# A change to a kernel

A Trainium2 kernel in raw Bass. Each change is traced through the code before it is run; then its result is given, and at the end why.

## The inputs

From the reference program:

~~~python
D_MODEL = 1024
BATCH = 1
SEQ = 256
DEPTH = 1
GRID_W = 64
CTX_LEN = 256
A_HEADS = 8
A_HEAD_DIM = 64
D_A = A_HEADS * A_HEAD_DIM
LORA_W = 64
LORA_A = 64
LORA_G = 128
B_HEADS = 8
B_HEAD_DIM = 64
D_B = B_HEADS * B_HEAD_DIM
WIN_H = 8
WIN_W = 16
N_EXPERTS = 16
N_GROUPS = 4
EXPERTS_PER_GROUP = N_EXPERTS // N_GROUPS
TOP_K = 2
D_EXPERT = 512
RMS_EPS = 1e-6
GN_EPS = 64e-5
IN_SPLITS = (D_A, D_A, D_A, 2 * LORA_W, 2 * LORA_A, LORA_G, D_B, D_B, D_B, D_MODEL, D_MODEL)
IN_COLS = sum(IN_SPLITS)
IN_OFFSETS = tuple(int(o) for o in np.cumsum(IN_SPLITS)[:-1])
DEPTH_2 = 2
HEAD_DIM = 64
Q_BLOCK = 128
MIX_W = 256
N_BRANCH = 4
SB_HEADS = 4
NSA_HEADS = 4
NSA_GATES = 3
CMP_LEN = 32
CMP_STRIDE = 16
SEL_LEN = 64
SEL_TOPK = 16
WINDOW = 512
RET_HEADS = 4
RET_CHUNK = 128
GLA_HEADS = 4
GLA_DK = 32
GLA_DV = 64
GLA_LOWRANK = 16
GLA_TAU = 16.0
GLA_CHUNK = 64
PEER_HEADS = 8
N_KEYS = 128
N_EXPERTS_2 = N_KEYS * N_KEYS
PEER_TOPK = 16
PEER_QDIM = 256
PEER_BLOCK = 128
LN_EPS = 1e-5
def setup_inputs(seed=0):
    out = dict(first_inputs(seed))
    for name, value in second_inputs(seed + 1).items():
        if name != "x":
            out[name + "_2"] = value
    return out
def setup_inputs(seed=0):
    import zlib
    import numpy as np
    out = dict(_drawn_inputs(seed))
    spreads = {}
    factors = {'rw_w_lora_b': 4.612,
     'rw_k_a': 3.291,
     'rw_ln_g': 3.457,
     'rw_ln_b': 5.805,
     'na_q_g': 6.798,
     'na_k_g': 8.0,
     'na_rpb': 3.301,
     'nsa_cmp_pos_2': 5.32,
     'ret_gn_g_2': 26.851,
     'ret_gn_b_2': 25.591,
     'gla_w_alpha_2': 4.84,
     'gla_b_alpha_2': 8.0,
     'gla_norm_g_2': 24.931,
     'nsa_cmp_wk_2': 3.187}
    for name, (base, spread) in spreads.items():
        noise = np.random.default_rng([zlib.crc32(name.encode()), seed]).standard_normal(out[name].shape)
        drawn = base * np.exp(spread * noise) if base else spread * noise
        out[name] = jnp.asarray(drawn.astype(out[name].dtype))
    for name, factor in factors.items():
        out[name] = (out[name] * factor).astype(out[name].dtype)
    return out
~~~

## The kernel

This version passes the check below. Parts that the changes do not touch are left out, as marked.

~~~python
from contextlib import ExitStack
import numpy as np
import concourse.bass as bass
from concourse import mybir
F32 = mybir.dt.float32
F32R = mybir.dt.float32r
U32 = mybir.dt.uint32
I32 = mybir.dt.int32
ALU = mybir.AluOpType
ACT = mybir.ActivationFunctionType
AX = mybir.AxisListType.X
P = 128
D = 1024
KT = D // P
SEQ = 256
CTX = 256
ALL = CTX + SEQ
TT = SEQ // P
TILE = 2048
RING = 6
COLUMNS = (slice(0, TILE // 2), slice(TILE // 2, TILE))
NH = 8
HD = 64
# ... lines 24 to 32 left out
class Stage:
    def __init__(self, nc, name):
        self.nc, self.name, self.sems, self.count = nc, name, {}, {}
    def __getitem__(self, what):
        if what not in self.sems:
            self.sems[what] = self.nc.alloc_semaphore(f"{self.name}_{what}")
# ... lines 39 to 43 left out
    def link(self, eng, ins, what):
        ins.then_inc(self[what], 1)
        self.count[what] += 1
        eng.wait_ge(self[what], self.count[what])
# ... lines 48 to 50 left out
class Core:
    def __init__(self, nc, ctx):
        self.nc, self.ctx = nc, ctx
        self.bank = [ctx.enter_context(nc.psum_tensor(f"bank{i}", [P, 512], F32)) for i in range(8)]
        self.ring = ctx.enter_context(nc.sbuf_tensor("ring", [P, RING, TILE], F32))
    def keep(self, name, shape, dt=F32):
        return self.ctx.enter_context(self.nc.sbuf_tensor(name, shape, dt))
# ... lines 58 to 87 left out
    S = Stage(nc, name)
# ... lines 89 to 95 left out
def product(pe, out, terms):
    for n, (lhsT, rhs) in enumerate(terms):
        ins = pe.matmul(out, lhsT, rhs, start=(n == 0), stop=(n == len(terms) - 1))
    return ins
# ... lines 100 to 111 left out
    S = Stage(C.nc, name)
# ... lines 113 to 122 left out
def linear(C, name, tiles, jobs, kt=KT, extra=None, pairs=(), ahead=(), lead=None, loaded=0, ring=RING, beside=None):
    nc = C.nc
    S = Stage(nc, name)
    by = []
    for j, job in enumerate(jobs):
# ... lines 128 to 140 left out
        _, _, cols, turned, _, _, n, _, _, _ = jobs[j]
# ... lines 142 to 242 left out
def norm(C, name, rows, eps, centred=False, ahead=()):
    nc = C.nc
    S = Stage(nc, name)
    n = rows[0][4]
    with ExitStack() as local:
        work = local.enter_context(nc.sbuf_tensor(name + "_work", [P, KT, n], F32))
        cent = local.enter_context(nc.sbuf_tensor(name + "_cent", [P, KT, n], F32)) if centred else None
        mean = local.enter_context(nc.sbuf_tensor(name + "_mean", [P, n], F32))
        rstd = local.enter_context(nc.sbuf_tensor(name + "_rstd", [P, n], F32))
# ... lines 252 to 309 left out
MOD_REST = 16
# ... lines 311 to 314 left out
    S = Stage(nc, "opening")
    early = 4
    ones = C.sq["ones"]
# ... lines 318 to 320 left out
        rstd = local.enter_context(nc.sbuf_tensor("x_rstd", [P, ALL], F32))
# ... lines 322 to 409 left out
    S = Stage(nc, "heads")
    bank = C.bank
    kk = W["kk"]
    with ExitStack() as local:
        sb = lambda name, shape: local.enter_context(nc.sbuf_tensor(name, shape, F32))
        sq = sb("head_sq", [P, 10, 512])
# ... lines 416 to 498 left out
def delta(C, Z, W, B):
# ... lines 500 to 504 left out
    CC = 2
    bank = C.bank
# ... lines 507 to 521 left out
    V, yT = Z["v"], W["y"]
# ... lines 523 to 535 left out
    with nc.Block() as block:
        @block.tensor
        def _(pe):
# ... lines 539 to 569 left out
            for step in range(STEPS):
# ... lines 571 to 573 left out
                for d in range(2):
# ... lines 575 to 580 left out
                    for q in range(2):
# ... lines 582 to 587 left out
                        for p in range(2 * q, 2 * q + 2):
                            for n, src in enumerate((bb, kn)):
                                for i, c in quads:
# ... lines 591 to 593 left out
                                    if latent:
                                        pe.matmul(out.rearrange("p (a t) -> p a t", a=2), src[half(i), d, p, half(c)],
                                                  query, start=True, stop=True)
# ... lines 597 to 753 left out
        def _(act):
# ... lines 755 to 759 left out
            def gains(n):
                S = stages[n]
                for d in range(2):
# ... lines 763 to 765 left out
                    for p in range(PAIRS):
                        ins = act.activation(W["a"][:, d, p, :], rate_bank(n, d)[:, p * P:(p + 1) * P], ACT.Sigmoid,
                                             bias=C.v["a0"][:, 4 * d + p:4 * d + p + 1])
                    ins.then_inc(S["a"], 1)
            def decays(n):
                S = stages[n]
                for d in range(2):
# ... lines 773 to 775 left out
                    for dst, scale in ((ein, 1.0), (eneg, -1.0)):
                        act.activation(dst[:, d, :, :].rearrange("p a c -> p (a c)"), bank[4 + d][:, :], ACT.Exp,
                                       scale=scale).then_inc(S["decays"], 1)
# ... lines 779 to 781 left out
            for step in range(STEPS):
# ... lines 783 to 812 left out
                for b in range(4):
                    act.wait_ge(S["solved"], b + 1)
                    act.activation(NT[:, 4 * b:4 * b + 4, :], bank[b][:, :].rearrange("p (u t) -> p u t", u=4), ACT.Copy,
                                   scale=-1.0).then_inc(S["nt"], 1)
# ... lines 817 to 828 left out
        def _(dve):
# ... lines 830 to 842 left out
            def operands(n, d):
                S = stages[n]
                parts = lambda a: a.rearrange("p a (c t) -> p a c t", c=CC)
                query, key, grown = parts(qr[:, d, :, 0:P]), parts(W["kk"][:, :, tok(n, d)]), parts(ein[:, d, :, :])
# ... lines 847 to 872 left out
            for step in range(STEPS):
# ... lines 874 to 878 left out
                def tails(d):
                    decay = whole(d).unsqueeze(3).broadcast_to([P, PAIRS, CC, CH])
                    parts = lambda a: a[:, d, :, :].rearrange("p a (c t) -> p a c t", c=CC)
# ... lines 882 to 964 left out
def head_norm(C, name, src, dst, eps, gain, shift, centred, nt=PAIRS, cols=SEQ):
    nc = C.nc
    S = Stage(nc, name)
    half = nt * cols // 512
    with ExitStack() as local:
        work = local.enter_context(nc.sbuf_tensor(name + "_w", [P, nt * cols], F32))
        root = local.enter_context(nc.sbuf_tensor(name + "_r", [P, nt * cols], F32))
        s2 = src[:, :, :].rearrange("p a c -> p (a c)")
        d2 = dst[:, :, :].rearrange("p a c -> p (a c)")
        with nc.Block() as block:
# ... lines 975 to 985 left out
            def _(act):
# ... lines 987 to 991 left out
                for i in range(half):
                    act.wait_ge(S["square_sum"], i + 1)
                    act.activation(root[:, i * 512:(i + 1) * 512], C.bank[4 + i][:, :], ACT.Sqrt, scale=1.0 / HD,
                                   bias=C.eps[eps]).then_inc(S["root"], 1)
# ... lines 996 to 1019 left out
def close(C, A, Z, y, ya, yb, gates, xT, mod):
    nc = C.nc
    S = Stage(nc, "close")
    bank = C.bank
# ... lines 1024 to 1026 left out
    rk, vT, sq = Z["q"], Z["kb"][:, 0:2, :], Z["kb"][:, 2:4, :]
    vT2 = vT.rearrange("p a (b c) -> p (a b) c", b=2)
    with ExitStack() as local:
        sb = lambda name, shape, dt=F32: local.enter_context(nc.sbuf_tensor(name, shape, dt))
        gb = sb("g_lora", [P, NH * HD])
        pick, back, root = sb("y_pick", [P, 12, ROWS1]), sb("y_back", [NH, PAIRS, P]), sb("y_root", [NH, SEQ])
# ... lines 1033 to 1206 left out
def na_attention(C, A, Z, qn, kn, yb):
    nc = C.nc
    S = Stage(nc, "na")
    units = [(h, t) for h in range(NH) for t in range(TT)]
    N = len(units)
    scale = HD ** -0.5
    with ExitStack() as local:
        sb = lambda name, shape: local.enter_context(nc.sbuf_tensor(name, shape, F32))
        bias = sb("na_bias", [P, 3, SEQ])
# ... lines 1216 to 1220 left out
        with nc.Block() as block:
# ... lines 1222 to 1235 left out
            def _(pe):
                def scores(n):
                    h, t = units[n]
                    r, p = slice(HD * (h % 2), HD * (h % 2) + HD), h // 2
                    if n >= 2:
                        pe.wait_ge(S["biased"], n - 1)
                    pe.matmul(C.bank[n % 2][:, :], qn[r, p, t * P:(t + 1) * P], kn[r, p, :],
                              start=True, stop=True).then_inc(S["scores"], 1)
# ... lines 1244 to 1269 left out
            def _(act):
                def exp(n):
                    act.wait_ge(S["max"], n + 1)
                    act.activation(sc[:, n % 3, :], sc[:, n % 3, :], ACT.Exp, bias=mx[:, n:n + 1],
                                   accum_out=rs[:, n:n + 1]).then_inc(S["exp"], 1)
# ... lines 1275 to 1314 left out
def moe(C, A, h2, xT, mod):
    nc = C.nc
    S = Stage(nc, "moe")
# ... lines 1318 to 1338 left out
    with ExitStack() as local:
        sb = lambda name, shape, dt=F32: local.enter_context(nc.sbuf_tensor(name, shape, dt))
# ... lines 1341 to 1374 left out
        sums = lambda s, c: C.bank[4 + 2 * (s % 2) + c]
        with nc.Block() as block:
# ... lines 1377 to 1575 left out
            def _(dve):
# ... lines 1577 to 1611 left out
                spread = lambda a: flat8(a).unsqueeze(2).broadcast_to([P, TT * 4, 4])
# ... lines 1613 to 1691 left out
def first_block(C, A, xT, consts):
    nc = C.nc
    with ExitStack() as outer:
        sb = lambda name, shape: outer.enter_context(nc.sbuf_tensor(name, shape, F32))
# ... lines 1696 to 1705 left out
        with ExitStack() as mid:
# ... lines 1707 to 1711 left out
            with ExitStack() as local:
# ... lines 1713 to 1717 left out
                sums = local.enter_context(nc.sbuf_tensor("mod_sums", [P, 2 * MOD_REST], F32))
# ... lines 1719 to 1721 left out
                def lead_high(S, act):
                    for k in range(KT):
                        for c, gain, q in sides:
                            ins = act.activation(h[0][:, k, c], xn[:, k, c], ACT.Identity, scale=gain[:, k:k + 1],
                                                 bias=mod[:, k:k + 1, q])
# ... lines 1727 to 1758 left out
                        S.link(dve, dve.tensor_tensor(mod[:, a:, 0], sums[:, :], M["bias"][:, a:], ALU.add), "mod")
# ... lines 1760 to 1784 left out
            with ExitStack() as local:
                sl = lambda name, shape: local.enter_context(nc.sbuf_tensor(name, shape, F32))
                W = {"kk": C.ring[:, 5, :].rearrange("p (a c) -> p a c", a=PAIRS),
# ... lines 1788 to 1823 left out
TOPK = 16
PH = 8
KEYS = 128
DN_ALPHA = 4.0 ** 0.25
TILES2 = 29
MIX_AHEAD = 3
# ... lines 1830 to 1832 left out
def mixers(C, A, l_, v2, V, xT, mg, o, spare):
    nc = C.nc
    S = Stage(nc, "mix")
    GATES = 13
    TS = MIX_AHEAD
    JOBS = 2 * TILES2
    STRAIGHT = (2, 5, 8, 11)
    scale = HD ** -0.5
# ... lines 1841 to 1845 left out
    bank = C.bank
# ... lines 1847 to 1850 left out
    with ExitStack() as local:
        sb = lambda name, shape, dt=F32: local.enter_context(nc.sbuf_tensor("x_" + name, shape, dt))
        Z = {n: sb(n, [P, 2, SEQ]) for n in ("sq", "sk", "sv", "rq", "rk", "rv", "rg", "gv", "gr", "nq", "nk", "nvx")}
# ... lines 1854 to 1889 left out
        work = {2: Z["rq"], 3: Z["rk"]}
        root = {2: Z["rv"], 3: Z["gv"]}
        by = ["av"[j % 2] for j in range(JOBS)]
# ... lines 1893 to 1909 left out
        with nc.Block() as block:
# ... lines 1911 to 1938 left out
            def _(pe):
# ... lines 1940 to 2081 left out
                def scores(n):
                    t, h = units[n]
                    if n:
                        pe.wait_ge(S["biased"], n)
                    else:
                        pe.wait_ge(S["cmp_pT"], 2)
                        pe.wait_ge(S["doubled"], 32)
                    for b in range(2):
                        ins = pe.matmul(bank[5][:, b * SEQ:(b + 1) * SEQ], Z["nq"][rows(h), h // 2, t * P:(t + 1) * P],
                                        Z["nk"][rows(h), b, :], start=True, stop=True)
                    ins.then_inc(S["scores"], 1)
# ... lines 2093 to 2135 left out
            def _(act):
# ... lines 2137 to 2243 left out
                def exp(n):
                    act.wait_ge(S["max"], n + 1)
                    for b in range(2):
                        part = sc[:, n % 2, b * SEQ:(b + 1) * SEQ]
                        ins = act.activation(part, part, ACT.Exp, bias=mx[:, n, b:b + 1], accum_out=rs[:, n, b:b + 1])
                    ins.then_inc(S["exp"], 1)
# ... lines 2250 to 2284 left out
            def _(dve):
# ... lines 2286 to 2291 left out
                def take(j):
                    n, q = j // 2, j % 2
                    dve.wait_ge(S["job"], j + 1)
# ... lines 2295 to 2306 left out
                def first():
# ... lines 2308 to 2315 left out
                    for q in range(2):
                        for h in (2 * q, 2 * q + 1):
                            dve.wait_ge(S["sums"], h + 1)
                            S.link(dve, dve.tensor_tensor(z[:, h, :], z[:, h, :], bank[3 + h % 2][:, :], ALU.add), "added")
# ... lines 2320 to 2372 left out
                    dve.scalar_tensor_tensor(out=flat(branch[2]), in0=bank[3][:, :], scalar=-1.0 / HD, in1=flat(branch[2]),
                                             op0=ALU.mult, op1=ALU.add).then_inc(S["centred"], 1)
# ... lines 2375 to 2377 left out
                    for n, (i, gain) in enumerate(((3, V["gla_g"]), (2, V["gn_g"]))):
                        dve.wait_ge(S["root"], n + 1)
# ... lines 2380 to 2391 left out
                def second():
# ... lines 2393 to 2409 left out
                    dve.tensor_tensor(pc[:, :, :], pc[:, :, :], wide(cm[:, :]), ALU.subtract).then_inc(S["cmp_s"], 1)
# ... lines 2411 to 2426 left out
                def begin(n):
                    dve.wait_ge(S["scores"], n + 1)
# ... lines 2429 to 2436 left out
                def normalise(n):
                    t, h = units[n]
                    dve.wait_ge(S["exp"], n + 1)
                    L(dve.reciprocal(rs[:, n, :], rs[:, n, :]))
                    L(dve.tensor_tensor(rs[:, n, :], rs[:, n, :], ng[:, t, 3 * h + 1:3 * h + 3], ALU.mult))
                    for b in range(2):
                        part = sc[:, n % 2, b * SEQ:(b + 1) * SEQ]
                        dve.tensor_scalar(part, part, rs[:, n, b:b + 1], None, ALU.mult).then_inc(S["probs"], 1)
# ... lines 2445 to 2468 left out
def merge(C, A, l_, V, xT, mg, o):
    nc = C.nc
    S = Stage(nc, "merge")
    NB = 4
    PAIR = KT // 2
    bank = C.bank
# ... lines 2475 to 2477 left out
    work = mg[:, 0:KT, :]
    mean, rstd = mg[:, KT, :], mg[:, KT + 1, :]
    with ExitStack() as local:
        sb = lambda name, shape: local.enter_context(nc.sbuf_tensor(name, shape, F32R))
        mh = sb("merged_halves", [P, 2, KT, SEQ])
        w2 = sb("merge_weights", [P, 4, 2, TILE // 2])
        with nc.Block() as block:
            @block.sync
            def _(sp):
                for n in range(BRANCH_AHEAD, NB):
                    sp.dma_start(branch_tile(C, n), A["w_branch"][l_ * 4 + n, :, :]).then_inc(S[f"loaded{n}"], 16)
                for n in range(NB, 2 * NB):
                    if n >= RING:
                        sp.wait_ge(S["pair"], PAIR * (n - RING + 1))
                    sp.dma_start(branch_tile(C, n), A["w_out2"][l_ * 4 + n - NB, :, :]).then_inc(S[f"loaded{n}"], 16)
                sp.wait_ge(S["low"], 2 * NB)
                for n in range(WQ_AHEAD):
                    sp.dma_start(query_tile(C, n), A["peer_wq"][l_ * 8 + n, :, :]).then_inc(S["ahead"], 16)
                sp.wait_ge(S["ahead"], 16 * WQ_AHEAD)
            @block.tensor
            def _(pe):
                for i in range(NB):
                    for b in range(PAIR):
                        if i:
                            pe.wait_ge(S["gated"], PAIR * (i - 1) + b + 1)
                        if i >= BRANCH_AHEAD:
                            pe.wait_ge(S[f"loaded{i}"], 16)
# ... lines 2505 to 2509 left out
                def column_sum(m):
                    pe.wait_ge(S["x"], m + 1)
                    ins = pe.matmul(bank[4][:, 0:SEQ], C.sq["ones"], xT[:, m, :], start=(m == 0), stop=(m == KT - 1))
                    return ins
                for m in range(KT):
# ... lines 2515 to 2525 left out
                    ins.then_inc(S["job"], 1)
                    if m:
                        column_sum(m - 1)
                column_sum(KT - 1).then_inc(S["sum"], 1)
                for k in range(KT):
                    if k % 2 == 0:
                        pe.wait_ge(S["squares"], k // 2 + 1)
                    ins = pe.matmul(bank[5][:, 0:SEQ], C.sq["ones"], work[:, k, :], start=(k == 0), stop=(k == KT - 1))
                ins.then_inc(S["square_sum"], 1)
            @block.scalar
            def _(act):
                def high(p):
                    n = NB + p // 2
                    if p % 2 == 0:
                        act.wait_ge(S[f"loaded{n}"], 16)
                    if p >= 4:
                        act.wait_ge(S["job"], p - 3)
                    act.activation(w2[:, p % 4, 0, :], branch_tile(C, n)[:, COLUMNS[p % 2]], ACT.Copy).then_inc(S["high"], 1)
# ... lines 2544 to 2550 left out
                act.wait_ge(S["sum"], 1)
                act.activation(mean, bank[4][:, 0:SEQ], ACT.Copy, scale=1.0 / D).then_inc(S["mean"], 1)
                for b in range(PAIR):
                    act.wait_ge(S["centred"], b + 1)
                    act.activation(two(work, 2 * b), two(xT, 2 * b), ACT.Square).then_inc(S["squares"], 1)
                act.wait_ge(S["square_sum"], 1)
                act.activation(rstd, bank[5][:, 0:SEQ], ACT.Sqrt, scale=1.0 / D, bias=C.eps[2]).then_inc(S["root"], 1)
                for k in range(KT):
                    act.wait_ge(S["scaled"], k + 1)
# ... lines 2560 to 2562 left out
            def _(dve):
                def low(p):
                    dve.wait_ge(S["high"], p + 1)
                    dve.tensor_tensor(w2[:, p % 4, 1, :], branch_tile(C, NB + p // 2)[:, COLUMNS[p % 2]],
                                      w2[:, p % 4, 0, :].bitcast(F32), ALU.subtract).then_inc(S["low"], 1)
# ... lines 2568 to 2570 left out
                def total(i, b):
                    dve.wait_ge(S["gated"], PAIR * i + b + 1)
                    if i > 1:
                        dve.wait_ge(S["added"], PAIR * (i - 2) + b + 1)
                    dve.tensor_tensor(gate(i, b), gate(i, b), gate(i - 1, b), ALU.add)\
                       .then_inc(S["merged" if i == 3 else "added"], 1)
                def merged_low(b):
                    dve.wait_ge(S["merged_high"], b + 1)
                    dve.tensor_tensor(two(mh[:, 1, :, :], 2 * b), merged(b), two(mh[:, 0, :, :], 2 * b).bitcast(F32),
                                      ALU.subtract).then_inc(S["merged_low"], 1)
# ... lines 2581 to 2596 left out
                for m in range(KT):
                    if m + 4 < KT:
                        low(m + 4)
                    dve.wait_ge(S["job"], m + 1)
                    dve.scalar_tensor_tensor(out=xT[:, m, :], in0=xT[:, m, :], scalar=DN_ALPHA, in1=bank[m % 4][:, 0:SEQ],
                                             op0=ALU.mult, op1=ALU.add).then_inc(S["x"], 1)
                dve.wait_ge(S["mean"], 1)
                for b in range(PAIR):
                    x = xT[:, 2 * b:2 * b + 2, :]
                    dve.tensor_tensor(x, x, mean.unsqueeze(1).broadcast_to([P, 2, SEQ]), ALU.subtract)\
                       .then_inc(S["centred"], 1)
                dve.wait_ge(S["root"], 1)
                S.link(dve, dve.reciprocal(rstd, rstd), "inverse")
                for k in range(KT):
                    dve.wait_ge(S["squares"], k // 2 + 1)
                    dve.scalar_tensor_tensor(out=xT[:, k, :], in0=xT[:, k, :], scalar=V["ln1_g"][:, k:k + 1], in1=rstd,
                                             op0=ALU.mult, op1=ALU.mult).then_inc(S["scaled"], 1)
        S.close()
WQ_SLOT = 3
WQ_AHEAD = 3
def query_tile(C, n):
    return C.ring[:, WQ_SLOT + n % WQ_AHEAD, :]
def peer(C, A, l_, x1, spare, V):
    nc = C.nc
    S = Stage(nc, "peer")
    U = TT * PH
# ... lines 2623 to 2650 stand in the diff
        diag = sb("peer_diag", [P, 2, GK, P])
        top = sb("peer_top", [P, 2, TOPK])
        ti = sb("peer_ti", [P, 2, TOPK], U32)
        tf = sb("peer_tf", [P, 2, TOPK])
        cand = sb("peer_cand", [P, TOPK * TOPK])
        spot = sb("peer_spot", [P, TOPK * TOPK])
        bi = sb("peer_bi", [P, TOPK], U32)
        part = sb("peer_part", [P, 2, TOPK], U32)
        pf = sb("peer_pf", [P, 2, TOPK])
        iota = sb("peer_iota", [P, TOPK])
        gate = sb("peer_gate", [P, U, TOPK])
        chosen = sb("peer_chosen", [P, TOPK])
        den = sb("peer_den", [P, U])
        inv = sb("peer_inv", [P, U])
        index = sb("peer_index", [P, U, TOPK], U32)
        acts = sb("peer_act", [P, 2, TOPK])
        gel = sb("peer_gelu", [P, 2, GK])
# ... lines 2668 to 2673 stand in the diff
            return max([i for i in range(j) if place[i] == place[j]], default=None)
        def row(j):
            return places[place[j]]
        def landed(eng, j):
            eng.wait_ge(S[f"row{place[j]}"], 16 * use[j])
        qbank = lambda j: C.bank[2 + j % 2][:, 0:SEQ]
        sbank = lambda h: C.bank[4 + h % 2]
        with nc.Block() as block:
# ... lines 2682 to 2692 stand in the diff
            def _(pool):
                pool.iota(iota[:, :], pattern=[[1, TOPK]], base=0, channel_multiplier=0,
                          allow_small_or_imprecise_dtypes=True).then_inc(S["iota"], 1)
                for j in range(ROWS):
# ... lines 2697 to 2702 stand in the diff
                        pool.wait_ge(S["sums"], earlier(j) + 1)
                    pool.indirect_dma_start(
                        out=row(j), out_offset=None, in_=A["peer_uv"],
                        in_offset=bass.IndirectOffsetOnAxis(ap=index[:, g, k:k + 1], axis=0))\
                        .then_inc(S[f"row{place[j]}"], 16)
            @block.tensor
            def _(pe):
                def job(j):
# ... lines 2711 to 2723 stand in the diff
                        for q in range(2):
                            ins = pe.matmul(sbank(h)[:, (2 * t + q) * P:(2 * t + q + 1) * P],
                                            qv[:, 2 * h + q, t * P:(t + 1) * P], keys[:, 2 * h + q, :],
                                            start=True, stop=True)
                    ins.then_inc(S["scores"], 1)
                def turn_rows(t):
                    if t:
                        pe.wait_ge(S["x_out"], 2)
                    for k in range(KT):
# ... lines 2733 to 2739 stand in the diff
                        turn_rows(j // 2)
                        scores(j // 2)
                    if j in (6, 8):
                        scores(j // 2 - 1)
# ... lines 2744 to 2765 stand in the diff
                    for i in range(size):
                        j = j0 + i
                        for c in range(2):
                            ins = pe.matmul(C.bank[2 * t + c][:, :], diag[:, q % 2, i, :],
# ... lines 2770 to 2790 stand in the diff
                    act.wait_ge(S["scores"], h + 1)
                    act.activation(s[:, :, :].rearrange("p (t a) c -> p t a c", t=TT)[:, :, 2 * h:2 * h + 2, :],
                                   sbank(h)[:, :].rearrange("p (t a c) -> p t a c", t=TT, a=2), ACT.Copy)\
                       .then_inc(S["scores_out"], 1)
                def exp(g):
# ... lines 2796 to 2807 stand in the diff
                    act.wait_ge(S["x_turned"], t + 1)
# ... lines 2809 to 2839 stand in the diff
                    act.activation(gel[:, q % 2, 0:size], acts[:, g % 2, c:c + size], ACT.Gelu).then_inc(S["gelu"], 1)
                    act.wait_ge(S["weights"], q + 1)
                    if q >= 2:
                        act.wait_ge(S["sums"], groups[q - 1][2])
                    for n in range(size):
# ... lines 2845 to 2871 stand in the diff
                def step(ins):
                    ins.then_inc(S["search"], 1)
                    count[0] += 1
                def settle():
                    dve.wait_ge(S["search"], count[0])
                def search(g, piece):
                    a, b = slice(0, 8), slice(8, 16)
                    square = [P, TOPK, TOPK]
                    c3 = cand[:, :].rearrange("p (a b) -> p a b", a=TOPK)
                    w3 = spot[:, :].rearrange("p (a b) -> p a b", a=TOPK)
                    two = [s[:, 2 * g + q, :] for q in range(2)]
                    if piece == 0:
                        dve.wait_ge(S["scores_out"], g % PH + 1)
# ... lines 2885 to 2903 left out
                    if piece == 2:
# ... lines 2905 to 2913 left out
                        step(dve.tensor_scalar(gate[:, g, :], chosen[:, :], chosen[:, 0:1], None, ALU.subtract))
                        settle()
                    if piece == 3:
                        step(dve.tensor_scalar(part[:, 0, :], bi[:, :], 4, None, ALU.logical_shift_right))
                        step(dve.tensor_scalar(part[:, 1, :], bi[:, :], 15, None, ALU.bitwise_and))
                        settle()
                        step(dve.tensor_copy(pf[:, :, :], part[:, :, :]))
                        settle()
                        for q, w in ((0, c3), (1, w3)):
                            step(dve.tensor_tensor(w, pf[:, q, :].unsqueeze(2).broadcast_to(square),
                                                   iota[:, :].unsqueeze(1).broadcast_to(square), ALU.is_equal))
                        settle()
                        for q, w in ((0, c3), (1, w3)):
                            step(dve.tensor_tensor(w, w, tf[:, q, :].unsqueeze(1).broadcast_to(square), ALU.mult))
                        settle()
                        for q, w in ((0, c3), (1, w3)):
                            step(dve.tensor_reduce(pf[:, q, :], w, AX, ALU.add))
                        settle()
                        step(dve.scalar_tensor_tensor(out=pf[:, 0, :], in0=pf[:, 0, :], scalar=float(KEYS),
# ... lines 2933 to 2965 stand in the diff
                    if i == 0:
                        dve.wait_ge(S["exp"], g + 1)
                        dve.reciprocal(inv[:, g:g + 1], den[:, g:g + 1]).then_inc(S["inverse"], 1)
                    for j in range(j0, j0 + size):
                        landed(dve, j)
                        u = row(j)[:, 0:D]
                        dve.tensor_tensor_reduce(u, u, xtok[:, t, :], 1.0, 0.0, ALU.mult, ALU.add,
                                                 acts[:, g % 2, j % TOPK:j % TOPK + 1]).then_inc(S["dots"], 1)
                    if g + 2 < U:
                        search(g + 2, i)
                    dve.wait_ge(S["inverse"], g + 1)
                    dve.wait_ge(S["gelu"], q + 1)
                    c = j0 % TOPK
                    dve.scalar_tensor_tensor(out=wts[:, q % 2, 0:size], in0=gel[:, q % 2, 0:size], scalar=inv[:, g:g + 1],
# ... lines 2980 to 2993 stand in the diff
    with ExitStack() as outer:
        so = lambda name, shape: outer.enter_context(nc.sbuf_tensor(name, shape, F32))
        v2 = so("vec2", [P, VEC2_COLS])
        spare = so("spare", [P, KT, SEQ])
        V = {name: v2[:, at:at + n] for name, (at, n) in VEC2_AT.items()}
        with ExitStack() as mid:
# ... lines 3000 to 3002 left out
            mixers(C, A, l_, v2, V, xT, mg, o, spare)
            merge(C, A, l_, V, xT, mg, o)
        peer(C, A, l_, xT, spare, V)
def second_block(C, A, xT):
    norm(C, "ln_in", [(xT[:, :, :], xT[:, :, :], C.v["lnin_g"], C.v["lnin_b"], SEQ)], 2, centred=True,
         ahead=[(C.ring[:, n, :], A["w_in2"][n, :, :]) for n in range(MIX_AHEAD)])
    with C.nc.Fori(0, 2) as l_:
        layer(C, A, l_, xT)
VEC2 = [("gn_g", 2), ("gn_b", 2), ("gla_g", 2), ("ln1_g", 8), ("ln1_b", 8), ("ln2_g", 8), ("ln2_b", 8), ("offset", 1)]
# ... lines 3012 to 3015 left out
def build(nc, A, out):
    with ExitStack() as ctx:
        C = Core(nc, ctx)
        square = C.keep("square", [P, len(SQUARE), P])
        C.sq = {k: square[:, i, :] for i, k in enumerate(SQUARE)}
        epst = C.keep("eps", [P, len(EPS)])
        C.eps = [epst[:, i:i + 1] for i in range(len(EPS))]
        C.masks = C.keep("masks", [P, 5, CH])
        vec = C.keep("vec", [P, VEC_COLS])
        C.v = {}
# ... lines 3026 to 3032 left out
        S = Stage(nc, "end")
# ... lines 3034 to 3065 left out
def lay_out(I):
    f = {k: np.asarray(v) for k, v in I.items()}
    A = {}
# ... lines 3069 to 3133 left out
    cols = lambda a, n: w[:, :, a:a + n]
# ... lines 3135 to 3163 left out
    arrays, A = {}, {}
    for name, a in lay_out(inputs).items():
        arrays[f"in_{name}"] = a
        A[name] = nc.dram_tensor(f"in_{name}", a.shape, mybir.dt.from_np(a.dtype), kind="ExternalInput").ap()
# ... lines 3168 to 3172 left out
~~~

## The check

Each version is built for the chip and then run in the instruction-level simulator with its race detector on. The run must end, and the outputs must be finite and agree with the reference within bounds. A version can fail by a data race, a semaphore race, a deadlock, NaN or inf, wrong values, a read of memory that it has not written, or a refusal by the build. The simulator fills memory that was never written with NaN and refuses most reads of bytes that still belong to an earlier tile.

## Change 1, to the kernel above

~~~diff
--- before.py
+++ after.py
@@ -2623,28 +2623,28 @@
     ROWS = U * TOPK
     NS = 13
     FEWER = 3 * (NS - 2)
-    FIRST = 10
+    FIRST = 9
     GK = 4
     PARTS = TOPK // GK
     groups = []
     for g in range(U):
         j = g * TOPK
-        for i, n in enumerate((4, 4, 4, 4) if g + 1 < U else (4, 4, 4, 2, 1, 1)):
+        for i, n in enumerate((4, 4, 4, 4) if g + 1 < U else (4, 4, 2, 2, 2, 1, 1)):
             groups.append((g, i, j, n))
             j += n
     NG = len(groups)
     JOBS = 2 * PH
     offset = V["offset"]
-    TS = WQ_AHEAD
     flat = lambda n: C.ring[:, n, :]
     s = C.ring[:, 0:2, :].rearrange("p a (u c) -> p (a u) c", c=KEYS)
     xtok = flat(2).rearrange("p (t c) -> p t c", t=TT)
     y = flat(3).rearrange("p (t c) -> p t c", t=TT)
-    work = y[:, 0, :].rearrange("p (k t) -> p k t", k=KT)
     with ExitStack() as local:
         sb = lambda name, shape, dt=F32: local.enter_context(nc.sbuf_tensor(name, shape, dt))
-        mean = sb("peer_mean", [P, P])
-        rstd = sb("peer_rstd", [P, P])
+        total = sb("peer_total", [P, TT, 2])
+        mean = sb("peer_mean", [P, TT])
+        spread = sb("peer_spread", [P, TT])
+        shift = sb("peer_shift", [P, TT])
         uv = sb("uv_rows", [P, NS - 3, 2 * D])
         qv = sb("peer_q", [P, 2 * PH, SEQ])
         keys = sb("peer_keys", [P, 2 * PH, KEYS])
@@ -2668,6 +2668,8 @@
         wts = sb("peer_wts", [P, 2, GK])
         places = [flat(4), flat(5)] + [uv[:, n, :] for n in range(NS - 3)] + \
                  [spare[:, :, :].rearrange("p k t -> p (k t)")]
+        query = {n: query_tile(C, n) for n in range(PH)}
+        query[3], query[4] = places[NS - 2], places[NS - 1]
         place = [2 + j % (NS - 2) if j < FEWER else (j - FEWER) % NS for j in range(ROWS)]
         use = [place[:j + 1].count(place[j]) for j in range(ROWS)]
         def earlier(j):
@@ -2682,11 +2684,14 @@
             @block.sync
             def _(sp):
                 sp.dma_start(keys[:, :, :], A["peer_keys"][l_, :, :, :]).then_inc(S["keys"], 16)
-                for n in range(TS, JOBS // 2):
-                    sp.wait_ge(S["job"], 2 * (n - TS) + 2)
-                    sp.dma_start(query_tile(C, n), A["peer_wq"][l_ * 8 + n, :, :]).then_inc(S[f"loaded{n % TS}"], 16)
+                for n in (3, 4, 6, 7, 5):
+                    if n >= 5:
+                        sp.wait_ge(S["job"], 2 * (n % WQ_AHEAD) + 2)
+                    sp.dma_start(query[n], A["peer_wq"][l_ * 8 + n, :, :]).then_inc(S[f"loaded{n}"], 16)
                 sp.wait_ge(S["dots"], ROWS)
                 for n in range(MIX_AHEAD):
+                    if n == 2:
+                        sp.wait_ge(S["combined"], 2 * TT)
                     sp.dma_start(C.ring[:, n, :], A["w_in2"][l_ * TILES2 + TILES2 + n, :, :]).then_inc(S["ahead"], 16)
                 sp.wait_ge(S["ahead"], 16 * MIX_AHEAD)
             @block.gpsimd
@@ -2697,6 +2702,8 @@
                     g, k = j // TOPK, j % TOPK
                     if k == 0:
                         pool.wait_ge(S["found"], g + 1)
+                    if j in (NS - 4, NS - 3):
+                        pool.wait_ge(S["job"], 8 if j == NS - 4 else 10)
                     if j == FEWER:
                         pool.wait_ge(S["job"], JOBS)
                     if earlier(j) is not None:
@@ -2711,13 +2718,14 @@
                     n = j // 2
                     if j >= 2:
                         pe.wait_ge(S["q_out"], j - 1)
-                    if n >= TS:
-                        pe.wait_ge(S[f"loaded{n % TS}"], 16 * (n // TS))
-                    w = query_tile(C, n)[:, COLUMNS[j % 2]]
+                    if n >= WQ_AHEAD:
+                        pe.wait_ge(S[f"loaded{n}"], 16)
+                    w = query[n][:, COLUMNS[j % 2]]
                     product(pe, qbank(j), [(w[:, k * P:(k + 1) * P], x1[:, k, :]) for k in range(KT)])\
                         .then_inc(S["job"], 1)
                 def scores(h):
                     pe.wait_ge(S["q_out"], 2 * h + 2)
+                    pe.wait_ge(S["keys"], 16)
                     if h >= 2:
                         pe.wait_ge(S["scores_out"], h - 1)
                     for t in range(TT):
@@ -2733,7 +2741,6 @@
                         ins = pe.transpose(C.bank[6 + k // 4][:, (k % 4) * P:(k % 4) * P + P],
                                            x1[:, k, t * P:(t + 1) * P], C.sq["ident"])
                     ins.then_inc(S["x_turned"], 1)
-                pe.wait_ge(S["keys"], 16)
                 for j in range(FIRST):
                     job(j)
                     if j in (1, 3):
@@ -2744,22 +2751,11 @@
                 def turn_back(t):
                     for k in range(KT):
                         if k % 4 == 0:
-                            pe.wait_ge(S["y"], 2 * t + k // 4 + 1)
-                        ins = pe.transpose(C.bank[4 + k // 2][:, (k % 2) * SEQ + t * P:(k % 2) * SEQ + (t + 1) * P],
+                            pe.wait_ge(S["normed"], 2 * t + k // 4 + 1)
+                        ins = pe.transpose(C.bank[4 + 2 * t + k // 4][:, (k % 4) * P:(k % 4) * P + P],
                                            y[:, t, k * P:(k + 1) * P], C.sq["ident"])
-                        if k % 2:
+                        if k % 4 == 3:
                             ins.then_inc(S["y_turned"], 1)
-                def column_sum(t):
-                    pe.wait_ge(S["x"], 4 * (t + 1))
-                    product(pe, C.bank[4][:, 0:P], [(C.sq["ones"], x1[:, k, t * P:(t + 1) * P]) for k in range(KT)])\
-                        .then_inc(S["sum"], 1)
-                def square_sum(t):
-                    for k in range(KT):
-                        if k % 4 == 0:
-                            pe.wait_ge(S["squares"], 2 * t + k // 4 + 1)
-                        ins = pe.matmul(C.bank[5][:, 0:P], C.sq["ones"], work[:, k, :], start=(k == 0),
-                                        stop=(k == KT - 1))
-                    ins.then_inc(S["square_sum"], 1)
                 for q, (g, i, j0, size) in enumerate(groups):
                     t = g // PH
                     pe.wait_ge(S["diag"], q + 1)
@@ -2770,21 +2766,13 @@
                                             row(j)[:, D + c * 512:D + (c + 1) * 512],
                                             start=(j % (PH * TOPK) == 0), stop=(j % (PH * TOPK) == PH * TOPK - 1))
                         ins.then_inc(S["sums"], 1)
-                    if q == 0:
-                        scores(4)
+                    if q in (1, 3, 5, 7):
+                        scores(4 + q // 2)
                     if FIRST + q < JOBS:
                         job(FIRST + q)
-                    if q in (2, 4, 6):
-                        scores(4 + q // 2)
-                    if q == PH * PARTS + 2:
+                    if q == PH * PARTS + 14:
                         turn_back(0)
-                    if q == PH * PARTS + 8:
-                        column_sum(0)
-                    if q == PH * PARTS + 16:
-                        square_sum(0)
                 turn_back(1)
-                column_sum(1)
-                square_sum(1)
             @block.scalar
             def _(act):
                 def scores_out(h):
@@ -2796,12 +2784,7 @@
                     act.wait_ge(S["found"], g + 1)
                     act.activation(gate[:, g, :], gate[:, g, :], ACT.Exp, accum_out=den[:, g:g + 1])\
                        .then_inc(S["exp"], 1)
-                def y_out(t):
-                    act.wait_ge(S["sums"], (t + 1) * PH * TOPK)
-                    for c in range(2):
-                        act.activation(y[:, t, c * 512:(c + 1) * 512], C.bank[2 * t + c][:, :], ACT.Copy)\
-                           .then_inc(S["y"], 1)
-                def query(j):
+                def query_out(j):
                     act.wait_ge(S["job"], j + 1)
                     act.activation(qv[:, j, :], qbank(j), ACT.Copy).then_inc(S["q_out"], 1)
                 def rows_out(t):
@@ -2809,31 +2792,32 @@
                     for i in range(2):
                         act.activation(xtok[:, t, i * 512:(i + 1) * 512], C.bank[6 + i][:, :], ACT.Copy)\
                            .then_inc(S["x_out"], 1)
-                for j in range(FIRST):
-                    query(j)
+                def totals(t):
+                    for c in range(2):
+                        act.wait_ge(S["combined"], 2 * t + c + 1)
+                        part = y[:, t, c * 512:(c + 1) * 512]
+                        act.activation(part, part, ACT.Copy, accum_out=total[:, t, c:c + 1]).then_inc(S["total"], 1)
+                def squares(t):
+                    act.wait_ge(S["mean"], t + 1)
+                    act.activation(uv[:, 0, 0:D] if t else xtok[:, 0, :], y[:, t, :], ACT.Square, bias=mean[:, t:t + 1],
+                                   accum_out=spread[:, t:t + 1]).then_inc(S["squares"], 1)
+                def root(t):
+                    act.wait_ge(S["squares"], t + 1)
+                    act.activation(spread[:, t:t + 1], spread[:, t:t + 1], ACT.Sqrt, scale=1.0 / D, bias=C.eps[2])\
+                       .then_inc(S["root"], 1)
+                def out(k, t):
+                    act.wait_ge(S["y_turned"], 2 * t + k // 4 + 1)
+                    act.activation(x1[:, k, t * P:(t + 1) * P], C.bank[4 + 2 * t + k // 4][:, (k % 4) * P:(k % 4) * P + P],
+                                   ACT.Identity, scale=V["ln2_g"][:, k:k + 1], bias=V["ln2_b"][:, k:k + 1])\
+                       .then_inc(S["out"], 1)
+                for j in range(FIRST - 1):
+                    query_out(j)
                     if j in (1, 3):
                         rows_out(j // 2)
                         scores_out(j // 2)
-                    if j in (6, 8):
-                        scores_out(j // 2 - 1)
-                def mean_out(t):
-                    act.wait_ge(S["sum"], t + 1)
-                    act.activation(mean[:, :], C.bank[4][:, 0:P], ACT.Copy, scale=1.0 / D).then_inc(S["mean"], 1)
-                def squares(t):
-                    for c in range(2):
-                        act.wait_ge(S["centred"], 2 * t + c + 1)
-                        act.activation(work[:, 4 * c:4 * c + 4, :], x1[:, 4 * c:4 * c + 4, t * P:(t + 1) * P], ACT.Square)\
-                           .then_inc(S["squares"], 1)
-                def root(t):
-                    act.wait_ge(S["square_sum"], t + 1)
-                    act.activation(rstd[:, :], C.bank[5][:, 0:P], ACT.Sqrt, scale=1.0 / D, bias=C.eps[2])\
-                       .then_inc(S["root"], 1)
-                def shift(t):
-                    for k in range(KT):
-                        act.wait_ge(S["scaled"], t * KT + k + 1)
-                        x = x1[:, k, t * P:(t + 1) * P]
-                        act.activation(x, x, ACT.Identity, bias=V["ln2_b"][:, k:k + 1]).then_inc(S["out"], 1)
-                exp(0)
+                    if j == 6:
+                        scores_out(2)
+                        exp(0)
                 for q, (g, i, j0, size) in enumerate(groups):
                     act.wait_ge(S["dots"], j0 + size)
                     c = j0 % TOPK
@@ -2845,27 +2829,31 @@
                         ins = act.activation(diag[:, q % 2, n, :], C.sq["ident"], ACT.Copy,
                                              scale=wts[:, q % 2, n:n + 1])
                     ins.then_inc(S["diag"], 1)
-                    if q and FIRST + q - 1 < JOBS:
-                        query(FIRST + q - 1)
-                    if q in (1, 3, 5, 7):
-                        scores_out(4 + q // 2)
+                    if FIRST - 1 + q < JOBS:
+                        query_out(FIRST - 1 + q)
+                    if q in (0, 2, 4, 6, 8):
+                        scores_out(3 + q // 2)
                     if i == PARTS - 1 and g + 1 < U:
                         exp(g + 1)
-                    if q == PH * PARTS + 1:
-                        y_out(0)
-                    if q == PH * PARTS + 10:
-                        mean_out(0)
-                    if q == PH * PARTS + 14:
+                    if q == PH * PARTS + 6:
+                        totals(0)
+                    if q == PH * PARTS + 9:
                         squares(0)
-                    if q == PH * PARTS + 18:
                         root(0)
-                    if q == PH * PARTS + 22:
-                        shift(0)
-                y_out(1)
-                mean_out(1)
+                    if q == PH * PARTS + 16:
+                        for k in range(0, 4):
+                            out(k, 0)
+                act.activation(total[:, 0, 0:1], total[:, 0, 0:1], ACT.Sqrt, scale=0.0, bias=C.eps[3])\
+                   .then_inc(S["table"], 1)
+                totals(1)
                 squares(1)
                 root(1)
-                shift(1)
+                act.wait_ge(S["inverse_root"], 2)
+                act.wait_ge(S["shift"], 2)
+                act.activation(y[:, 1, 512:D], y[:, 1, 512:D], ACT.Identity, scale=spread[:, 1:2], bias=shift[:, 1:2])\
+                   .then_inc(S["normed"], 1)
+                for k in range(0, 4):
+                    out(k, 1)
             @block.vector
             def _(dve):
                 count = [0]
@@ -2933,33 +2921,34 @@
                                                       in1=pf[:, 1, :], op0=ALU.mult, op1=ALU.add))
                         settle()
                         dve.tensor_scalar(index[:, g, :], pf[:, 0, :], offset, None, ALU.add).then_inc(S["found"], 1)
-                def update(t):
-                    for i in range(4):
-                        dve.wait_ge(S["y_turned"], 4 * t + i + 1)
-                        c = (slice(None), slice(2 * i, 2 * i + 2), slice(t * P, (t + 1) * P))
-                        dve.scalar_tensor_tensor(out=x1[c], in0=x1[c], scalar=DN_ALPHA,
-                                                 in1=C.bank[4 + i][:, :].rearrange("p (a c) -> p a c", a=2)
-                                                 [:, :, t * P:(t + 1) * P],
-                                                 op0=ALU.mult, op1=ALU.add).then_inc(S["x"], 1)
                 dve.wait_ge(S["iota"], 1)
                 for g in range(2):
                     for piece in range(PARTS):
                         search(g, piece)
+                def combine(t):
+                    dve.wait_ge(S["sums"], (t + 1) * PH * TOPK)
+                    for c in range(2):
+                        cols = slice(c * 512, (c + 1) * 512)
+                        dve.scalar_tensor_tensor(out=y[:, t, cols], in0=xtok[:, t, cols], scalar=DN_ALPHA,
+                                                 in1=C.bank[2 * t + c][:, :], op0=ALU.mult, op1=ALU.add)\
+                           .then_inc(S["combined"], 1)
                 def centre(t):
-                    dve.wait_ge(S["mean"], t + 1)
-                    for c in range(2):
-                        x = x1[:, 4 * c:4 * c + 4, t * P:(t + 1) * P]
-                        dve.tensor_tensor(x, x, mean[:, :].unsqueeze(1).broadcast_to([P, 4, P]), ALU.subtract)\
-                           .then_inc(S["centred"], 1)
-                def scaled(t):
+                    dve.wait_ge(S["total"], 2 * t + 2)
+                    S.link(dve, dve.tensor_tensor(mean[:, t:t + 1], total[:, t, 0:1], total[:, t, 1:2], ALU.add), "added")
+                    dve.tensor_scalar(mean[:, t:t + 1], mean[:, t:t + 1], -1.0 / D, None, ALU.mult).then_inc(S["mean"], 1)
+                def scaled(t, parts):
                     dve.wait_ge(S["root"], t + 1)
-                    S.link(dve, dve.reciprocal(rstd[:, :], rstd[:, :]), "inverse_root")
-                    dve.wait_ge(S["centred"], 2 * t + 2)
-                    dve.wait_ge(S["squares"], 2 * t + 2)
-                    for k in range(KT):
-                        x = x1[:, k, t * P:(t + 1) * P]
-                        dve.scalar_tensor_tensor(out=x, in0=x, scalar=V["ln2_g"][:, k:k + 1], in1=rstd[:, :],
-                                                 op0=ALU.mult, op1=ALU.mult).then_inc(S["scaled"], 1)
+                    S.link(dve, dve.reciprocal(spread[:, t:t + 1], spread[:, t:t + 1]), "inverse_root")
+                    S.link(dve, dve.tensor_tensor(shift[:, t:t + 1], mean[:, t:t + 1], spread[:, t:t + 1], ALU.mult), "shift")
+                    for c in range(parts):
+                        part = y[:, t, c * 512:(c + 1) * 512]
+                        dve.tensor_scalar(part, part, spread[:, t:t + 1], shift[:, t:t + 1], ALU.mult, ALU.add)\
+                           .then_inc(S["normed"], 1)
+                def out(k, t):
+                    dve.wait_ge(S["y_turned"], 2 * t + k // 4 + 1)
+                    dve.tensor_scalar(x1[:, k, t * P:(t + 1) * P], C.bank[4 + 2 * t + k // 4][:, (k % 4) * P:(k % 4) * P + P],
+                                      V["ln2_g"][:, k:k + 1], V["ln2_b"][:, k:k + 1], ALU.mult, ALU.add)\
+                       .then_inc(S["out"], 1)
                 dve.wait_ge(S["x_out"], 4)
                 for q, (g, i, j0, size) in enumerate(groups):
                     t = g // PH
@@ -2980,14 +2969,19 @@
                                              in1=gate[:, g, c:c + size], op0=ALU.mult, op1=ALU.mult)\
                        .then_inc(S["weights"], 1)
                     if q == PH * PARTS + 5:
-                        update(0)
+                        combine(0)
+                    if q == PH * PARTS + 8:
+                        centre(0)
                     if q == PH * PARTS + 12:
-                        centre(0)
-                    if q == PH * PARTS + 20:
-                        scaled(0)
-                update(1)
+                        scaled(0, 2)
+                    if q == PH * PARTS + 16:
+                        for k in range(4, KT):
+                            out(k, 0)
+                combine(1)
                 centre(1)
-                scaled(1)
+                scaled(1, 1)
+                for k in range(4, KT):
+                    out(k, 1)
         S.close()
 def layer(C, A, l_, xT):
     nc = C.nc
~~~

### Trace

1. Hunks in order.
- `FIRST` 10→9. The last group split becomes (4,4,2,2,2,1,1). `TS` and `work` go. Wide `mean`/`rstd` become [P,2] `mean`, `spread`, `shift` and [P,2,2] `total`.
- `query` is a dict: tiles 3 and 4 live in `places[11]` (uv slot 9) and `places[12]` (spare).
- SP: load order 3,4,6,7,5 on `loaded{n}`; the ring 2 preload waits on `combined`.
- Pool: rows 9 and 10 wait on `job`.
- PE: the `keys` wait moves into `scores`; scores 4..7 go at q 1,3,5,7; `turn_back` uses banks 4..7 and waits on `normed`; the column and square sums go.
- ACT: `y_out`, `mean_out` and `shift` go; `squares` and `root` are rewritten; `totals`, `out`, a Sqrt on `total` and a half normalisation are new.
- DVE: `update` becomes `combine`; `centre` and `scaled` are rewritten; `out` is new.

2. Query tiles. Tiles 0,1,2 sit in ring 3,4,5. Tile 6 goes to ring 3 after `job`≥2, 7 to ring 4 after 4, and 5 to ring 5 after 6: each wait covers both jobs of the old occupant. Tiles 3 and 4 need no wait, as their places are still unused. `job(6)` waits `loaded3`≥16, and each such semaphore has one DMA. Row 9 has place 2+9=11 and waits `job`≥8 (jobs 6,7 used tile 3). Row 10 has place 12 and waits `job`≥10. Rows 33 on wait `JOBS`. All reuse is covered.

3. Can Pool's row 10 deadlock? `job(9)` is issued by PE at q=0, which needs only rows 0..3. It waits `q_out`≥8, supplied by `query_out(7)` before ACT's loop. No cycle.

4. Scores. PE issues `scores(2)` at j=6 and `scores(3)` at j=8, the latter needing `q_out`≥8. At q=1 `scores(4)` needs `q_out`≥10, that is `query_out(9)` at ACT q=1, which needs `job(9)` from PE q=0. At q=7 `scores(7)` needs `q_out`≥16: `query_out(15)` at ACT q=7, after `job(15)` at PE q=6. ACT drains with `scores_out(3 + q // 2)` at q=0..8, giving heads 3..7. DVE at q=20 wants `scores_out`≥8 for `search(7, 0)`, met at ACT q=8. Bank 4+h%2 is reused only after `scores_out`≥h-1. `exp(0)` at j=6 needs `found` 1, which rests on head 0 alone. This order runs.

5. Groups. Fifteen times 4 plus 7 gives NG=67; the last group's sizes sum to 16. The `wts`, `diag` and `gel` width GK=4 holds size 4. Searches stop at g=13, so i up to 6 never reaches `search`.

6. First half, t=0. DVE q=37 `combine(0)` waits `sums`≥128, reads banks 0,1 and xtok, and writes y (ring 3). Tile 6 was last read there by jobs 12 and 13, earlier on PE, where the Trainium skill's TensorE page has matmuls complete in program order. ACT q=38 `totals(0)` waits `combined` 1,2. DVE q=40 waits `total`≥2, links the add, and sets the negated mean. ACT q=41 `squares(0)` waits `mean`≥1, scratching over xtok[:,0], whose last reader was `combine(0)`. DVE q=44 waits `root`≥1 and writes both halves, giving `normed` 1 then 2. PE q=46 transposes into banks 4,5. ACT and DVE at q=48 wait `y_turned` 1 and 2. Each wait is fed by an earlier step.

7. Arithmetic: `mean` holds -sum/D, Square adds it as bias, root is sqrt(var/D form + eps), and `shift` = mean·rstd, so y·rstd+shift is the centred value. `out` applies gain and bias per feature partition k after the transpose. Correct.

8. Is the ring 2 preload early? It waits `combined`≥4. `combine(1)` is the last xtok read, and the `squares(0)` write precedes it through `root`≥1 on DVE. Covered. `squares(1)` scratches uv[:,0,0:D], whose last DVE use is counted in `dots`, awaited by ACT. PE reads only columns D on. Disjoint.

9. The table-warming Sqrt overwrites total[:,0,0:1]; DVE read it before `mean` 1, which ACT has awaited. `C.eps[3]` depends on an `EPS` list that is left out.

10. Second half, t=1. Who increments `normed`? DVE `scaled(1,1)` runs
`S.link(... "shift")` and then, with parts=1, one `tensor_scalar` on y[:,1,0:512] with `.then_inc(S["normed"], 1)`. ACT runs
`act.wait_ge(S["inverse_root"], 2)`, `act.wait_ge(S["shift"], 2)`, and then an activation on y[:,1,512:D], also `.then_inc(S["normed"], 1)`. Before both, `normed` is 2.

11. PE in `turn_back(1)`: at k=0 it waits `normed`≥2·1+0+1=3, then transposes y[:,1,0:512]; at k=4 it waits ≥4. Value 3 is meant to be DVE's half. Does anything make ACT's increment come after DVE's? ACT waits only on `inverse_root` and `shift`, both raised before DVE issues its part, and neither wait follows the DVE part. The engines are independent processors by the Trainium skill's architecture page, so the two increments are unordered. If ACT's lands first, PE passes ≥3 and reads y[:,1,0:512] while DVE is still writing.

12. Does timing rescue it? The VectorE part, 512 fp32 SBUF elements, is likely shorter than the ScalarE one, so the values may come out right in a run. That is duration, not order: a wait for 3 can be met by either of two unordered increments. The wait for 4 is sound, since it needs both. At t=0 DVE alone increments `normed`.

13. `out` is also incremented by ACT and DVE, but no printed line waits on an intermediate value of it. Banks 6,7 at the end: ACT reads bank 6 after `y_turned` 3 and DVE bank 7 after 4, with PE past each.

14. Weighing: queries, scores, places, ring reuse and the t=0 tail close. The one fault is the shared `normed` semaphore in the second half, whose threshold 3 does not say which engine's half is finished. It exists on every schedule as a missing order, whichever increment happens to land first. The forecast is a semaphore race at PE's wait for `normed`≥3; a data race on y[:,1,0:512] is the same fault seen from memory.

Verdict before the run: it fails with a semaphore race (chance of passing: 6 in 100).

### Result

The version failed with a semaphore race.

~~~text
SemaphoreRace: PE (I-18283) waits for semaphore $227 peer_normed >= 3, which can be met by DVE (I-20457) (incremented it to 3) and also by Activation (I-18929) (incremented it to 4): on hardware the wait may pass after either.
~~~

## Trying a fix

Step 11 found it: PE's `peer_normed >= 3` is `turn_back(1)` at k=0, DVE's 3 comes from `scaled(1, 1)`, and Activation's 4 from its half of `y`. Counting ACT's half on `table`, which only ACT raises, keeps the split and needs no new semaphore.

~~~diff
--- before.py
+++ after.py
@@ -2752,5 +2752,8 @@
                     for k in range(KT):
                         if k % 4 == 0:
-                            pe.wait_ge(S["normed"], 2 * t + k // 4 + 1)
+                            if t and k:
+                                pe.wait_ge(S["table"], 2)
+                            else:
+                                pe.wait_ge(S["normed"], 2 * t + k // 4 + 1)
                         ins = pe.transpose(C.bank[4 + 2 * t + k // 4][:, (k % 4) * P:(k % 4) * P + P],
                                            y[:, t, k * P:(k + 1) * P], C.sq["ident"])
@@ -2852,5 +2855,5 @@
                 act.wait_ge(S["shift"], 2)
                 act.activation(y[:, 1, 512:D], y[:, 1, 512:D], ACT.Identity, scale=spread[:, 1:2], bias=shift[:, 1:2])\
-                   .then_inc(S["normed"], 1)
+                   .then_inc(S["table"], 1)
                 for k in range(0, 4):
                     out(k, 1)
~~~

`normed` now counts 1, 2, 3, all from DVE, and `table` counts 1, 2, all from ACT, so each wait names one half. PE at k=4 waits for `table` 2, which needs both ACT increments. `out` is raised by two engines, but no printed line waits on it. The remaining risk is a second fault that the first stop hid, in the last outputs or in wrong values; the printed order shows none. Chance of passing: 87 in 100.

The patched version passed the check.

The pass shows that the race is gone in the simulator and that the check finds no second fault behind it; the patched version was not run on a chip. The patch cures the fault: `normed` 3 now comes from DVE alone, and `table` 2 needs ACT's earlier Sqrt and then its half of `y`. It gives up nothing of the split between the engines, and no other printed wait needs mending.

## Why change 1 failed

For a wait for at least a count, where every increment is 1 as here, an increment it did not count is safe only if ordered after the wait or after the counted increments; ACT's was ordered after neither. The message reports the result: the wait for 3 can be met by either increment. The Trainium skill's architecture page has engines synchronise only through semaphores. Before the change ACT alone raised `y`, the count `turn_back` waited for. On a chip, PE may transpose a half of `y` that DVE has not finished (not run).

The trace in hindsight. Steps 10 and 11 decided it, and they hold: `normed` 2 before both increments, a wait for 3, and no ACT wait behind DVE's part.

The result confirms step 12's caution: DVE did land first in the run, yet the wait was still refused. The patched version, which keeps the remaining code, supports in the simulator the closures on query tiles, scores, the first half and ring reuse. Step 9 left `C.eps[3]` to an `EPS` list that is left out; that pass shows no failure there, but the value stays unprinted. Step 12's duration estimate was marked likely and the finding did not rest on it.

To carry over. When a change splits one stage's work between two engines, check every intermediate threshold on a semaphore that both increment: where every increment is 1, as here, unless each increment that the wait does not count is ordered after the wait or after those it counts, a wait below their full sum does not say whose part is done.
